# A change to a kernel

A Trainium2 kernel in Tile. Each change is traced through the code before it is run; then its result is given, and at the end why.

## The inputs

From the reference program:

~~~python
D_MODEL = 1024
BATCH = 1
SEQ = 512
DEPTH = 2
DEC_BATCH = 1
DEC_SEQ = 512
PAST_LEN = 128
N_META = 16
N_MIXERS = 2
N_GDN_LAYERS = (DEPTH + 1) // 2
N_MLA_LAYERS = DEPTH // 2
NORM_EPS = 1e-6
GDN_HEADS = 8
GDN_DK = 128
GDN_DV = 256
GDN_CONV = 5
GDN_CHUNK = 64
GDN_QK_WIDTH = GDN_HEADS * GDN_DK
GDN_V_WIDTH = GDN_HEADS * GDN_DV
GDN_CONV_CH = 2 * GDN_QK_WIDTH + GDN_V_WIDTH
GDN_IN = GDN_CONV_CH + GDN_V_WIDTH + 4 * GDN_HEADS
MLA_HEADS = 16
MLA_Q_LORA = 512
MLA_KV_LORA = 256
MLA_NOPE = 128
MLA_ROPE = 64
MLA_DQK = MLA_NOPE + MLA_ROPE
MLA_DV = 128
MLA_V_WIDTH = MLA_HEADS * MLA_DV
MLA_IN = MLA_Q_LORA + MLA_KV_LORA + MLA_ROPE + MLA_V_WIDTH
ROPE_THETA = 10000.0
Q_BLOCK = 128
kernel_name = 'hybrid_gdn_mla_bidir_encoder'
_drawn_inputs = setup_inputs
def setup_inputs(seed: int = 0) -> dict:
    key = jax.random.key(seed)
    ks = jax.random.split(key, 20)
    f32 = jnp.float32
    def nrm(k, shape, scale):
        return jax.random.normal(k, shape, f32) * scale
    def gain(k, shape):
        return 1.0 + 0.02 * jax.random.normal(k, shape, f32)
    dt = jnp.exp(jax.random.uniform(ks[6], (N_GDN_LAYERS, 2, GDN_HEADS), f32,
                                    math.log(0.001), math.log(0.1)))
    dt_bias = dt + jnp.log(-jnp.expm1(-dt))
    a_log = jnp.log(jax.random.uniform(ks[5], (N_GDN_LAYERS, 2, GDN_HEADS), f32, 1.0, 16.0))
    return {
        'x_prompt': nrm(ks[0], (BATCH, SEQ, D_MODEL), 1.0),
        'x_sample': nrm(ks[1], (DEC_BATCH, DEC_SEQ, D_MODEL), 1.0),
        'meta_tokens': nrm(ks[2], (N_META, D_MODEL), 1.0),
        'ln_g': gain(ks[3], (DEPTH, D_MODEL)),
        'gdn_w_in': nrm(ks[4], (N_GDN_LAYERS, D_MODEL, GDN_IN), D_MODEL ** -0.5),
        'gdn_conv_w': nrm(ks[7], (N_GDN_LAYERS, GDN_CONV, GDN_CONV_CH), GDN_CONV ** -0.5),
        'gdn_a_log': a_log,
        'gdn_dt_bias': dt_bias,
        'gdn_o_norm_g': gain(ks[8], (N_GDN_LAYERS, GDN_DV)),
        'gdn_w_out': nrm(ks[9], (N_GDN_LAYERS, GDN_V_WIDTH, D_MODEL), GDN_V_WIDTH ** -0.5),
        'mla_w_in': nrm(ks[10], (N_MLA_LAYERS, D_MODEL, MLA_IN), D_MODEL ** -0.5),
        'mla_q_norm_g': gain(ks[11], (N_MLA_LAYERS, MLA_Q_LORA)),
        'mla_kv_norm_g': gain(ks[12], (N_MLA_LAYERS, MLA_KV_LORA)),
        'mla_w_uq': nrm(ks[13], (N_MLA_LAYERS, MLA_Q_LORA, MLA_HEADS * MLA_DQK), MLA_Q_LORA ** -0.5),
        'mla_w_ukv': nrm(ks[14], (N_MLA_LAYERS, MLA_KV_LORA, MLA_HEADS * (MLA_NOPE + MLA_DV)), MLA_KV_LORA ** -0.5),
        'mla_qk_q_g': gain(ks[15], (N_MLA_LAYERS, MLA_DQK)),
        'mla_qk_k_g': gain(ks[16], (N_MLA_LAYERS, MLA_DQK)),
        'mla_w_out': nrm(ks[17], (N_MLA_LAYERS, MLA_V_WIDTH, D_MODEL), MLA_V_WIDTH ** -0.5),
    }
def setup_inputs(seed=0):
    import zlib
    import numpy as np
    out = dict(_drawn_inputs(seed))
    spreads = {}
    factors = {'ln_g': 3.461,
     'gdn_o_norm_g': 5.683,
     'mla_q_norm_g': 8.0,
     'mla_kv_norm_g': 8.0,
     'mla_qk_q_g': 8.0,
     'mla_qk_k_g': 8.0}
    for name, (base, spread) in spreads.items():
        noise = np.random.default_rng([zlib.crc32(name.encode()), seed]).standard_normal(out[name].shape)
        drawn = base * np.exp(spread * noise) if base else spread * noise
        out[name] = __import__('jax').numpy.asarray(drawn.astype(out[name].dtype))
    for name, factor in factors.items():
        out[name] = (out[name] * factor).astype(out[name].dtype)
    return out
~~~

## The kernel

This version passes the check below. Parts that the changes do not touch are left out, as marked.

~~~python
from contextlib import ExitStack
from itertools import chain
import concourse.bass as bass
import concourse.tile as tile
from concourse import mybir
from concourse._compat import with_exitstack
F32 = mybir.dt.float32
F32R = mybir.dt.float32r
F16 = mybir.dt.float16
AF = mybir.ActivationFunctionType
ALU = mybir.AluOpType
AX = mybir.AxisListType
PSUM = bass.MemoryType.PSUM
DRAM = bass.MemoryType.DRAM
T = 528
NM = 16
EPS = 1e-6
KC = (0, 264)
class Trunk:
    def __init__(self, ctx, tc, ins, outs):
        self.tc, self.nc, self.ins, self.outs = tc, tc.nc, ins, outs
        self.ctx = ctx
        self.cn = ctx.enter_context(tc.tile_pool(name="cn", bufs=1))
        self.dr = ctx.enter_context(tc.tile_pool(name="dr", space=DRAM, bufs=1))
        self.sa = ctx.enter_context(tc.tile_pool(name="sa", bufs=1, reuse_waits="tile"))
        self.n = 0
        self.inner = None
        self.last_mx = self.last_P = None
        self.next_pool(self.BUFS1, self.PBUFS1)
    def next_pool(self, bufs, pbufs):
        if self.inner is not None:
            self.inner.close()
        self.inner = self.ctx.enter_context(ExitStack())
        self.BUFS, self.PBUFS = bufs, pbufs
        self.sb = self.inner.enter_context(self.tc.tile_pool(name="sb", bufs=1, reuse_waits="tile"))
        self.ps = self.inner.enter_context(self.tc.tile_pool(name="ps", space=PSUM, bufs=1, reuse_waits="tile"))
    BUFSA = dict(hnH=1, hnL=1, wraw=3, wh=3, wl=3, acc=4, raw=2)
    BUFS1 = dict(kq=4, kd0=2, kd1=2, kn=3, qe=4, bp=4, ssq=2, vt=2, zs=3, T1=1, X1=1, ms=3,
                 D=2, B=2, Dm=2, Q=1, oa=2, S0=1, S1=1, r=2, ot=1, vH=3, vL=3, osq=2, y=2, ss=4, rs=4, sq=2,
                 beta=2, gg=2, gh=2, gl=2, ex=2, ne=2, gm=2)
    BUFS2 = dict(sqr=2, kss=2, ce=2, rk=2, sqH=1, sqL=1, kH=3, kL=3, qH=3, qL=3, kst=2, zs=3, qs=4, P=2, SQ0=2, SQ1=2, mx=3, sm=3)
    PBUFS2 = dict(pj=2, S=2, tr=1, x=1)
    PBUFS1 = dict(pj=2, tr=2, lv=1, ch0=1, ch1=1, po=1)
    def t(self, tag, shape, dt=F32):
        if tag in self.BUFSA:
            b = self.BUFSA[tag]
            return self.sa.tile(shape, dt, tag=tag, name=tag, bufs=b)
        b = self.BUFS.get(tag, 1)
        return self.sb.tile(shape, dt, tag=tag, name=tag, bufs=b)
    def keep(self, tag, shape, dt=F32):
        return self.cn.tile(shape, dt, tag=tag, name=tag, bufs=1)
    def p(self, tag, shape):
        b = self.PBUFS.get(tag, 1)
        return self.ps.tile(shape, F32, tag=tag, name=tag, bufs=b)
    def d(self, tag, shape, dt=F32):
        self.n += 1
        return self.dr.tile(shape, dt, tag=f"{tag}{self.n}", name=f"{tag}{self.n}")
    def mm3(self, out, a, b, first=True, last=True):
        (ah, al), (bh, bl) = a, b
        mm = self.nc.tensor.matmul
        mm(out, ah, bh, start=first, stop=False)
        mm(out, ah, bl, start=False, stop=False)
        mm(out, al, bh, start=False, stop=last)
    def mm3v(self, out, a, b):
        mm = self.nc.tensor.matmul
        mm(out, a[0], b[0], start=True, stop=False)
        mm(out, a[1], b[0], start=False, stop=False)
        mm(out, a[0], b[1], start=False, stop=True)
    def sub(self, eng, out, a, hi):
        if hi.dtype == F32R:
            hi = hi.bitcast(F32)
        return eng.tensor_tensor(out, a, hi, op=ALU.subtract)
    def rsqrt(self, out, a):
        n = a.shape[0]
        self.nc.gpsimd.tensor_tensor(out, a, self.mhalf[:n, 0:a.shape[1]], op=ALU.pow)
    def setup(self):
        nc, I = self.nc, self.ins
        G = nc.gpsimd
        ones = self.ones = self.keep("ones", [128, 128])
        G.memset(ones, 1.0)
        self.ones_r = self.keep("onesr", [128, 128], F32R)
        nc.vector.tensor_copy(self.ones_r, ones)
        self.mhalf = self.keep("mhalf", [128, 16])
        G.memset(self.mhalf, -0.5)
        self.eps = self.keep("eps", [128, 1])
        G.memset(self.eps, EPS)
        def sel(name, cm, step, base, op, keep=False):
            o = (self.keep if keep else self.t)(name, [128, 128])
            G.affine_select(o, ones, pattern=[[step, 128]], base=base, channel_multiplier=cm, compare_op=op, fill=0.0)
            return o
        self.ident = sel("ident", 1, -1, 0, ALU.is_equal, True)
        le = sel("le", -1, 1, 0, ALU.is_ge)
        ge = sel("ge", 1, -1, 0, ALU.is_ge)
        gt = sel("sq", 1, -1, 0, ALU.is_gt)
        lt = sel("sq", -1, 1, 0, ALU.is_gt)
        self.incl = (le, ge)
        self.strict_r = []
        for nm, m in (("gtr", gt), ("ltr", lt)):
            r = self.t(nm, [128, 128], F32R)
            nc.vector.tensor_copy(r, m)
            self.strict_r.append(r)
        self.strict = tuple(r.bitcast(F32) for r in self.strict_r)
        self.mpair = self.keep("mpair", [16, 2, 16])
        nc.vector.tensor_copy(self.mpair[:, 0], le[0:16, 0:16])
        nc.vector.tensor_copy(self.mpair[:, 1], ge[0:16, 0:16])
        b16 = self.keep("b16", [128, 8])
        G.affine_select(b16, ones[:, 0:8], pattern=[[-16, 8]], base=0, channel_multiplier=1,
                        compare_op=ALU.is_ge, fill=0.0)
        G.affine_select(b16, b16, pattern=[[16, 8]], base=15, channel_multiplier=-1,
                        compare_op=ALU.is_ge, fill=0.0)
        self.par = self.keep("par", [128, 2])
        nc.vector.tensor_reduce(self.par, b16.rearrange("p (a b) -> p b a", b=2), axis=AX.X, op=ALU.add)
        self.two = self.keep("two", [128, 2])
        G.memset(self.two, 0.0)
        for j in range(2):
            G.memset(self.two[64 * j:64 * j + 64, j:j + 1], 1.0)
        self.phalf = self.keep("phalf", [128, 8])
        G.memset(self.phalf, 0.5)
        self.mW = self.t("mW", [80, 192], F32R)
        self.mR = self.t("mR", [80, 256], F32R)
        self.mV = self.t("mV", [80, 256], F32R)
        self.mG = self.t("mG", [80, 2, 2, 16], F32R)
        self.mO = self.t("mO", [80, 256])
        G.memset(self.mO, 0.0)
        for t in (self.mW, self.mR, self.mV, self.mG):
            G.memset(t.bitcast(F32), 0.0)
    def setup_vectors(self):
        nc, I, G = self.nc, self.ins, self.nc.gpsimd
        self.meta = self.d("meta", [48, 128, NM])
        self.E2 = self.t("E2", [128, 8, 2, 16])
        self.T3 = self.t("T3", [128, 8, 2, 32])
        self.XF = [self.t("XF%d" % i, [128, 8, 128]) for i in range(2)]
        for t in [self.E2, self.T3] + self.XF:
# ... lines 134 to 140 left out
        def rows(ap, n):
            nonlocal row
            nc.sync.dma_start(cb[row:row + n], ap)
            row += n
# ... lines 145 to 169 left out
    def gate_vectors(self):
        nc, I = self.nc, self.ins
        self.alog = self.keep("alog", [128, 16])
        nc.sync.dma_start(self.alog, I["gdn_a_log"].rearrange("o d h -> o (d h)").to_broadcast([128, 16]))
        self.dtb = self.keep("dtb", [128, 16])
        nc.sync.dma_start(self.dtb, I["gdn_dt_bias"].rearrange("o d h -> o (d h)").to_broadcast([128, 16]))
        self.nea = self.keep("nea", [128, 16])
        nc.scalar.activation(self.nea, self.alog, AF.Exp)
        nc.vector.tensor_scalar(self.nea, self.nea, -1.0, None, op0=ALU.mult)
    def weights(self, parts, kt, width=128, hk=4):
        nc = self.nc
        res = []
        for k0 in range(0, kt, hk):
# ... lines 183 to 190 left out
            for k in range(hk):
                res.append((wh[:, k], wl[:, k]))
        return res
    def project(self, w, rhs, kt, c0, n, tag="pj", m=128):
        ps = self.p(tag, [m, n])
        for k in range(kt):
            h, l = rhs(k) if callable(rhs) else (rhs[0][:, k], rhs[1][:, k])
            self.mm3(ps, w[k], (h[:, c0:c0 + n], l[:, c0:c0 + n]),
                     first=(k == 0), last=(k == kt - 1))
        return ps
    def columns(self, s):
        return ((NM, 256), (NM + 256, 256)) if s else ((0, 264), (264, 264))
    def tiles(self):
        return [(4, 0, NM)] + [(i, NM + 128 * i, 128) for i in range(4)]
    def load_x(self, s, i, n, tag="B", c=slice(0, 1024)):
        xt = self.t(tag, [128, c.stop - c.start])
        src = self.ins["meta_tokens"] if i == 4 else self.ins["x_prompt" if s == 0 else "x_sample"][0, 128 * i:128 * i + 128]
        self.nc.sync.dma_start(xt[:n], src[:, c])
        return xt
    def l1_norm(self, s):
        nc = self.nc
        hh = self.t("hnH", [128, 8, T], F32R)
        hl = self.t("hnL", [128, 8, T], F32R)
        tiles = self.tiles()[s:]
# ... lines 215 to 217 left out
        for j, (i, c0, n) in enumerate(tiles):
            if j == 2:
                nc.sync.dma_start(lng, self.ins["ln_g"][0:1, :].to_broadcast([128, 1024]))
            if s == 0:
                xs.append(self.load_x(s, i, n, ("B", "D", "B", "D", "kq")[j]))
        for j, (i, c0, n) in enumerate(tiles):
# ... lines 224 to 228 left out
            else:
                xt = [self.load_x(s, i, n, "acc", c) for c in halves]
            sc = self.t("sq", [128, 4])
            ss, rs = sc[:, 0:1], sc[:, 1:2]
            if s == 0:
                junk = self.t("oa", [128, 1024])
                nc.scalar.activation(junk[:n], xs[j][:n], AF.Square, accum_out=ss[:n])
            else:
                s2 = sc[:, 2:4]
                for g, x in enumerate(xt):
                    nc.scalar.activation(hl[:, 4 * g:4 * g + 4, c0:c0 + n], x.rearrange("p (a b) -> p a b", a=4), AF.Square, accum_out=s2[:, g:g + 1])
                nc.vector.tensor_tensor(ss, s2[:, 0:1], s2[:, 1:2], op=ALU.add)
            nc.vector.tensor_scalar(ss[:n], ss[:n], 1.0 / 1024, EPS, op0=ALU.mult, op1=ALU.add)
            self.rsqrt(rs[:n], ss[:n])
            if s == 0:
                nc.vector.scalar_tensor_tensor(xs[j][:n], xs[j][:n], rs[:n], lng[:n], op0=ALU.mult, op1=ALU.mult)
            else:
                for x, c in zip(xt, halves):
                    nc.vector.scalar_tensor_tensor(x, x, rs, lng[:, c], op0=ALU.mult, op1=ALU.mult)
            for g in range(2):
                ps = self.p(("tr", "lv", "tr", "po")[2 * (j % 2) + g] if s == 0 else "tr", [128, 4, n])
# ... lines 250 to 253 left out
            yield
        return hh, hl
    def l1_gates(self, s, hn):
        nc = self.nc
        w = self.weights([(0, self.ins["gdn_w_in"][0, :, 6144:6176])], 8, 32)
        if s == 0:
            self.gate_vectors()
# ... lines 261 to 268 left out
        ps = self.p("tr", [128, 5, 32])
# ... lines 270 to 278 left out
        nc.vector.reciprocal(beta, beta)
        x = self.t("sq", [128, 5, 16])
        nc.vector.tensor_tensor(x, ba[:, :, 16:32], self.dtb.unsqueeze(1).to_broadcast([128, 5, 16]), op=ALU.add)
        a = self.t("sq", [128, 5, 16])
        nc.vector.scalar_tensor_tensor(a, x, -1.0, x, op0=ALU.mult, op1=ALU.min)
        nc.scalar.activation(a, a, AF.Exp)
        nc.scalar.activation(a, a, AF.Ln, bias=1.0)
        gg = self.t("gg", [128, 5, 16])
        nc.vector.scalar_tensor_tensor(gg, x, 0.0, a, op0=ALU.max, op1=ALU.add)
        nc.vector.tensor_tensor(gg, gg, self.nea.unsqueeze(1).to_broadcast([128, 5, 16]), op=ALU.mult)
        gh = self.t("gh", [128, 5, 16], F32R)
        gl = self.t("gl", [128, 5, 16], F32R)
# ... lines 291 to 311 left out
        g["ne"] = ne
        return g
    def project_tokens(self, w, hn, s):
        for c0, n in self.columns(s):
            yield c0, c0 + n, self.project(w, hn, 8, c0, n)
    def conv_silu(self, w, hn, s, u, acc):
        nc = self.nc
        raw = self.t("raw", [128, T + 4])
# ... lines 320 to 335 left out
    def stack(self, dst, src):
        A, V = self.nc.scalar, self.nc.vector
        A.copy(dst[0:16], src)
        A.copy(dst[64:80], src)
        self.sub(V, dst[32:48], src, dst[0:16])
    def split(self, name, src, shape, eng=None):
        h = self.t(name + "H", shape, F32R)
        l = self.t(name + "L", shape, F32R)
        self.nc.scalar.copy(h, src)
        self.sub(eng or self.nc.vector, l, src, h)
        return h, l
    def gdn_front(self, s, h, hn, g, u):
        nc = self.nc
        V, A, G, PE = nc.vector, nc.scalar, nc.gpsimd, nc.tensor
        W = self.ins["gdn_w_in"][0]
# ... lines 351 to 357 left out
        ssq = self.t("ssq", [128, 2, 5])
        G.memset(ssq, 1.0)
        junk = self.t("sq", [128, 128])
        kd = []
        for j in range(2):
# ... lines 363 to 367 left out
            if j == 0:
                for d in range(2):
                    n = 3 + d
                    t = self.t("kd%d" % d, [128, n, 128])
                    V.tensor_tensor(t[:, 0:n], ps[:, 0:n], ex[:, 1, d, 0:n, h].unsqueeze(2).to_broadcast([128, n, 128]), op=ALU.mult)
                    kd.append(t)
            yield
        ps = self.p("tr", [16, 2, 128])
# ... lines 376 to 387 left out
        bp = self.t("bp", [128, 5, 2])
        V.tensor_tensor(bp, g["beta"][:, :, h:16:8], ssq[:, 0].unsqueeze(2).to_broadcast([128, 5, 2]), op=ALU.mult)
        Df = self.t("D", [128, 8, 128])
        D = [Df[:, 0:4], Df[:, 4:8]]
        for d in range(2):
            ps = self.p("tr", [128, 4, 128])
            for j, gg in enumerate((g["gh"], g["gl"])):
                gm = self.t("gm", [128, 4, 128], F32R)
                G.tensor_tensor(gm, self.incl[d].unsqueeze(1).to_broadcast([128, 4, 128]),
                                gg[:, 0:4, 8 * d + h:8 * d + h + 1].to_broadcast([128, 4, 128]), op=ALU.mult)
                PE.matmul(ps, self.strict_r[d], gm, start=(j == 0), stop=(j == 1))
            t = D[d]
# ... lines 400 to 405 left out
        for k, gg in enumerate((g["gh"], g["gl"])):
            V.tensor_tensor(gmm[0:16, k], self.mpair, gg[0:16, 4, h:16:8].unsqueeze(2).to_broadcast([16, 2, 16]), op=ALU.mult)
        ps = self.p("tr", [16, 2, 16])
        for d in range(2):
            PE.matmul(ps[:, d], self.strict_r[d][0:80, 0:16], gmm[:, 0, d], start=True, stop=False)
            PE.matmul(ps[:, d], self.strict_r[d][0:80, 0:16], gmm[:, 1, d], start=False, stop=True)
        Dm = self.t("Dm", [16, 2, 16])
        A.activation(Dm, ps, AF.Exp)
        V.tensor_tensor(Dm, Dm, self.mpair, op=ALU.mult)
        B = self.t("B", [128, 8, 128])
        for tp in range(2):
# ... lines 417 to 429 left out
        at = Df
        ps = self.p("tr", [16, 2, 16])
# ... lines 432 to 446 left out
        Y = self.t("Y", [66, 16, 16])
# ... lines 448 to 450 left out
        for r in range(15):
            m, c = 15 - r, r + 1
            tv = tmp[:, 0:m * c].rearrange("p (a b) -> p a b", a=m)
            V.tensor_tensor(tv, Bl[:, r + 1:16, r:r + 1].to_broadcast([66, m, c]),
                            Y[:, r:r + 1, 0:c].to_broadcast([66, m, c]), op=ALU.mult)
            V.tensor_tensor(Y[:, r + 1:16, 0:c], Y[:, r + 1:16, 0:c], tv, op=ALU.subtract)
        YT = self.t("Bs", [66, 16, 16])
# ... lines 458 to 469 left out
        X1 = self.t("X1", [128, 8, 16])
        for t, src in ((T1, Td), (X1, Xd)):
            nc.sync.dma_start(t, src.rearrange("a b -> (a b)").rearrange("(i p c) -> p i c", i=8, c=16))
        nc.sync.dma_start(ms[:, 32:64].rearrange("p (d c) -> p d c", d=2), Md.rearrange("d (r c) -> r d c", c=16))
        u.update(s=s, h=h, hn=hn, g=g, kq=kq, kd=kd, ms=ms, kn=kn, qe=qe, bp=bp, at=at,
                 B=B, T1=T1, X1=X1)
    def gdn_inverse(self, u):
        nc = self.nc
        V, A, PE = nc.vector, nc.scalar, nc.tensor
        B, T1, X1 = u["B"], u["T1"], u["X1"]
# ... lines 480 to 492 left out
        Q = self.t("Q", [128, 8, 16])
# ... lines 494 to 512 left out
        Q = self.t("Q", [128, 8, 32])
# ... lines 514 to 533 left out
        Q = self.t("Q", [128, 4, 64])
# ... lines 535 to 546 left out
    def gdn_v(self, u):
        nc = self.nc
        V, A, PE = nc.vector, nc.scalar, nc.tensor
        W = self.ins["gdn_w_in"][0]
        h, hn, kn = u["h"], u["hn"], u["kn"]
        vt = u["vt"] = self.t("vt", [128, 5, 256])
        for hf in range(2):
# ... lines 554 to 558 left out
            for i in range(4):
                PE.transpose(ps[:, i], vT[:, NM + 128 * i:NM + 128 * i + 128], self.ident)
            V.tensor_tensor(vt[:, 0:4, c], ps, kn[:, 0:4].unsqueeze(2).to_broadcast([128, 4, 128]), op=ALU.mult)
            ps = self.p("tr", [16, 128])
            PE.transpose(ps, vT[:, 0:NM], self.ident)
            A.activation(vt[0:16, 4, c], ps, AF.Copy, scale=kn[0:16, 4:5])
    def gdn_z(self, u):
        nc = self.nc
        V, A, PE = nc.vector, nc.scalar, nc.tensor
        W = self.ins["gdn_w_in"][0]
# ... lines 569 to 583 left out
    def gdn_scan(self, u, yd, pend):
        nc = self.nc
        V, A, PE = nc.vector, nc.scalar, nc.tensor
        h, g, kq, kd, ms, qe, bp, at, XF, vt, zs = (
            u[k] for k in ("h", "g", "kq", "kd", "ms", "qe", "bp", "at", "XF", "vt", "zs"))
# ... lines 589 to 591 left out
        def out(i):
            c0, n = at_tile[i]
            sq = self.mO if i == 4 else self.t("osq", [128, 256])
            m = 80 if i == 4 else 128
            ss = self.t("ss", [128, 1])
            A.activation(sq[:n], oa[:n, i], AF.Square, accum_out=ss[:n])
            V.tensor_scalar(ss[:n], ss[:n], 1.0 / 256, qe[:n, i:i + 1], op0=ALU.mult, op1=ALU.add)
            rs = self.t("rs", [128, 1])
            self.rsqrt(rs[:n], ss[:n])
            A.activation(sq[:n], oa[:n, i], AF.Copy, scale=rs[:n])
            ps = self.p("po", [128, 2, m])
            for hf in range(2):
                PE.transpose(ps[:, hf], sq[:m, 128 * hf:128 * hf + 128], self.ident[:m, :m])
            y = self.t("y", [128, 2, 128])
            V.tensor_tensor(y[:, :, 0:n], ps[:, :, 0:n], zs[:, :, c0:c0 + n], op=ALU.mult)
            nc.sync.dma_start(yv[:, :, c0:c0 + n], y[:, :, 0:n])
        oa = self.t("oa", [128, 5, 256])
        G = nc.gpsimd
        at2, kd2 = [], []
        for d in range(2):
            n = 3 + d
            for nm, src, m, res in (("kd", kd[d], n, kd2), ("at", at[:, 4 * d:4 * d + 4], 4, at2)):
                hi = self.t("%sH%d" % (nm, d), [128, m, 128], F32R)
                lo = self.t("%sL%d" % (nm, d), [128, m, 128], F32R)
                A.copy(hi[:, 0:m], src[:, 0:m])
                self.sub(G, lo[:, 0:m], src[:, 0:m], hi[:, 0:m])
                res.append((hi, lo))
        mW, mR, mV = self.mW, self.mR, self.mV
# ... lines 620 to 623 left out
        S = [self.t("S%d" % d, [128, 256]) for d in range(2)]
        order = ([4, 0, 1, 2, 3], [3, 2, 1, 0, 4])
        for k in range(5):
            for d in range(2):
# ... lines 628 to 644 left out
                else:
                    PE.matmul(pc[:n, 1], XF[:, 4 * d + i], r, start=True, stop=True)
                    vH = self.t("vH", [128, 256], F32R)
                    vL = self.t("vL", [128, 256], F32R)
                    A.activation(vH, pc[:, 1], AF.Copy, scale=b)
                    V.scalar_tensor_tensor(vL, pc[:, 1], b, vH.bitcast(F32), op0=ALU.mult, op1=ALU.subtract)
                po = self.p("po", [128, 2, 256])
                if k > 0:
                    PE.matmul(po[:n, 0], kq[:, 1, sl], S[d], start=True, stop=True)
                if k < 4:
                    if i == 4:
                        PE.matmul(pc[:, 0], mW[:, 64:192], mV, start=True, stop=True)
                    else:
                        self.mm3v(pc[:, 0], [x[:, i] for x in kd2[d]], (vH, vL))
                    if k == 0:
                        A.copy(S[d], pc[:, 0])
# ... lines 661 to 664 left out
                else:
                    self.mm3v(po[:, 1], [x[:, i] for x in at2[d]], (vH, vL))
                e = ex[:n, 0, d, i, h:h + 1]
                if k == 0:
                    A.copy(oa[:n, i], po[:n, 1])
                else:
                    t = self.t("ot", [128, 256])[:n] if i in seen else oa[:n, i]
                    A.copy(t, po[:n, 1])
                    V.scalar_tensor_tensor(t, po[:n, 0], e, t, op0=ALU.mult, op1=ALU.add)
                    if i in seen:
                        G.tensor_tensor(oa[:n, i], oa[:n, i], t, op=ALU.add)
                seen.add(i)
                yield
# ... lines 678 to 681 left out
    def pri(self, gen, off):
        while off:
            with self.tc.high_priority(offset=off):
                try:
                    next(gen)
                except StopIteration as e:
                    return e.value
            yield
        return (yield from gen)
    def out_transpose_x(self, s, hd):
        nc = self.nc
        for i, c0, n in self.tiles():
            for g in range(2):
                xt = self.load_x(s, i, n, "acc", slice(512 * g, 512 * g + 512))
                ps = self.p("tr", [128, 4, n])
                for k in range(4):
                    nc.tensor.transpose(ps[:, k], xt[:n, 128 * k:128 * k + 128], self.ident[:n, :n])
                ev = self.t("acc", [128, 4, n])
                nc.scalar.copy(ev, ps)
                nc.sync.dma_start(hd[4 * g:4 * g + 4, :, c0:c0 + n].rearrange("k p c -> p k c"), ev)
            yield
    def out_proj(self, yd, W, src, dst, q0, chunk, tags, finish=None, gain=None, rt=("raw",)):
        nc = self.nc
        ncol = T - q0
        for half in range(2):
# ... lines 707 to 726 left out
            for m in range(8):
                w = self.weights([(0, W[1024 * half:1024 * half + 1024, 128 * m:128 * m + 128])], 8)
                r = self.t(rt[(8 * half + m) % len(rt)], [128, T])
                nc.sync.dma_start(r[:, 0:ncol], src[m, :, q0:T] if half == 0 else dst[m])
                for c0 in range(0, ncol, chunk):
                    ps = self.project(w, yy, 8, c0, chunk)
                    nc.vector.tensor_tensor(r[:, c0:c0 + chunk], r[:, c0:c0 + chunk], ps, op=ALU.add)
                if half == 1 and finish is not None:
                    finish(m, r)
                else:
                    nc.sync.dma_start(dst[m], r[:, 0:ncol])
                yield
    def token_norm(self, dst, rsd, pss, tags):
        nc = self.nc
        def f(m, r):
            nc.sync.dma_start(dst[m], r[:, 0:T])
            sq = self.t("acc", [128, T])
            nc.scalar.activation(sq, r[:, 0:T], AF.Square)
            hl = [self.t(t, [128, T], F32R) for t in tags] if len(tags) == 2 else self.t(tags[0], [128, 2, T], F32R)
            hl = hl if len(tags) == 2 else [hl[:, 0], hl[:, 1]]
            nc.scalar.copy(hl[0], sq)
            self.sub(nc.vector, hl[1], sq, hl[0])
            for c, c0 in enumerate(KC):
                self.colsum(pss[c], hl, c0, 264, m == 0, m == 7)
            if m == 7:
                rs = self.t("acc", [128, T])
                for c, c0 in enumerate(KC):
                    nc.vector.tensor_scalar(rs[:, c0:c0 + 264], pss[c], 1.0 / 1024, EPS, op0=ALU.mult, op1=ALU.add)
                self.ln_rsqrt(rs)
                nc.sync.dma_start(rsd, rs[0:1])
        return f
    def ln_rsqrt(self, x):
        self.nc.scalar.activation(x, x, AF.Ln)
        self.nc.scalar.activation(x, x, AF.Exp, scale=-0.5)
    def l2_setup(self, rc, rs):
        nc = self.nc
        self.rc = self.t("rc", [128, T])
        self.rs_ = self.t("rsn", [128, T])
        nc.sync.dma_start(self.rc, rc)
        nc.sync.dma_start(self.rs_, rs)
        self.pst = [self.t("pst%d" % i, [80, 512], F32R) for i in range(2)]
        self.vst = [self.t("vst%d" % i, [80, 256], F32R) for i in range(2)]
        self.RL = [[self.t("RL%d%d" % (b, j), [128, 512], F32R) for j in range(2)] for b in range(2)]
        for t in self.pst + self.vst + self.RL[0] + self.RL[1]:
            nc.gpsimd.memset(t.bitcast(F32), 0.0)
    def swap(self, dst, src, c):
        for a, b in ((0, 32), (32, 0), (64, 96), (96, 64)):
            self.nc.sync.dma_start(dst[a:a + 32, 0:c], src[b:b + 32, 0:c])
    def colsum(self, ps, hl, c0, n, first, last):
        mm = self.nc.tensor.matmul
        mm(ps, self.ones_r, hl[0][:, c0:c0 + n], start=first, stop=False)
        mm(ps, self.ones_r, hl[1][:, c0:c0 + n], start=False, stop=last)
    def l2_prep(self, s, hd, rsd, out):
        nc = self.nc
        V, A, G, PE = nc.vector, nc.scalar, nc.gpsimd, nc.tensor
        W = self.ins["mla_w_in"][0]
        rs = self.t("acc", [128, T])
        nc.sync.dma_start(rs, rsd.to_broadcast([128, T]))
        hh = self.t("h2H", [128, 8, T], F32R)
        hl = self.t("h2L", [128, 8, T], F32R)
        for k in range(8):
            h1 = self.t("acc", [128, T])
            nc.sync.dma_start(h1, hd[k])
            V.scalar_tensor_tensor(h1, h1, self.ln2[:, k:k + 1], rs, op0=ALU.mult, op1=ALU.mult)
            A.copy(hh[:, k], h1)
            self.sub(V, hl[:, k], h1, hh[:, k])
        hn = (hh, hl)
        yield
        ckv = oh, ol = self.t("ckvH", [128, 2, T], F32R), self.t("ckvL", [128, 2, T], F32R)
        pss = [self.p(t, [128, 264]) for t in ("x", "tr")]
        for j in range(2):
            w = self.weights([(0, W[:, 512 + 128 * j:640 + 128 * j])], 8)
            for c, c0 in enumerate(KC):
                cs = slice(c0, c0 + 264)
                ps = self.project(w, hn, 8, c0, 264)
                A.copy(oh[:, j, cs], ps)
                self.sub(V, ol[:, j, cs], ps, oh[:, j, cs])
                sq = self.t("raw", [128, 264])
                A.activation(sq, ps, AF.Square)
                self.colsum(pss[c], self.split("sq", sq, [128, 264]), 0, 264, j == 0, j == 1)
        rs = self.t("acc", [128, T])
        for c, c0 in enumerate(KC):
            V.tensor_scalar(rs[:, c0:c0 + 264], pss[c], 1.0 / 256, EPS, op0=ALU.mult, op1=ALU.add)
        self.ln_rsqrt(rs)
        for j in range(2):
            x = self.t("acc", [128, T])
            G.tensor_tensor(x, oh[:, j].bitcast(F32), ol[:, j].bitcast(F32), op=ALU.add)
            V.scalar_tensor_tensor(x, x, self.ckvg[:, j:j + 1], rs, op0=ALU.mult, op1=ALU.mult)
            A.copy(oh[:, j], x)
            self.sub(V, ol[:, j], x, oh[:, j])
# ... lines 817 to 824 left out
        ps = self.p("x", [88, 6])
# ... lines 826 to 828 left out
        V.tensor_scalar(kss, ps, 1.0 / 192, EPS, op0=ALU.mult, op1=ALU.add)
        sw = self.t("acc", [128, T])
        self.swap(sw, kpg, T)
        kpr = self.t("kpr", [128, T])
        V.tensor_tensor(kpr, kpg, self.rc, op=ALU.mult)
        V.tensor_tensor(sw, sw, self.rs_, op=ALU.mult)
        V.tensor_tensor(kpr, kpr, sw, op=ALU.add)
        yield
        cq = self.t("cqH", [128, 4, 512], F32R), self.t("cqL", [128, 4, 512], F32R)
        sm = self.t("sqr", [128, 512])
        for j in range(4):
            w = self.weights([(0, W[:, 128 * j:128 * j + 128])], 8)
            ps = self.project(w, hn, 8, NM, 512)
            gj = self.cqg[:, j:j + 1]
            A.activation(cq[0][:, j], ps, AF.Copy, scale=gj)
            sq = self.t("raw", [128, 512]) if j else sm
            A.activation(sq, ps, AF.Square)
            V.scalar_tensor_tensor(cq[1][:, j], ps, gj, cq[0][:, j].bitcast(F32), op0=ALU.mult, op1=ALU.subtract)
            if j:
                G.tensor_tensor(sm, sm, sq, op=ALU.add)
            if j < 3:
                yield
        ps = self.p("x", [128, 4])
        for i in range(4):
            PE.matmul(ps[:, i:i + 1], sm[:, 128 * i:128 * i + 128], self.ones[:, 0:1], start=True, stop=True)
        ce = self.t("ce", [128, 4])
        V.tensor_scalar(ce, ps, 192 * EPS / 512, 192 * EPS * EPS, op0=ALU.mult, op1=ALU.add)
        out.update(ce=ce, hn=hn, ckv=ckv, cq=cq, kpr=kpr, kss=kss)
        yield
    def pair(self, s, hp, c, yd):
        return dict(s=s, hp=hp, c=c, yd=yd, hs=(2 * hp, 2 * hp + 1), q={}, qs={}, k={}, kst={}, zs={})
    SIDES = [(slice(64 * j, 64 * j + 64), slice(64 - 64 * j, 128 - 64 * j)) for j in range(2)]
    def pair_qrope(self, u):
        nc = self.nc
        V, A, G, PE = nc.vector, nc.scalar, nc.gpsimd, nc.tensor
        UQ, cq, hs = self.ins["mla_w_uq"][0], u["c"]["cq"], u["hs"]
        w = self.weights([(64 * j, UQ[:, 192 * h + 128:192 * h + 192]) for j, h in enumerate(hs)], 4)
        ps = self.project(w, cq, 4, 0, 512)
        qg = self.t("acc", [128, 512])
        A.activation(qg, ps, AF.Copy, scale=self.qrg)
        sqr = self.t("sqr", [128, 512])
        A.activation(sqr, ps, AF.Square)
        sw = self.t("acc", [128, 512])
        self.swap(sw, qg, 512)
        G.tensor_tensor(qg, qg, self.rc[:, NM:T], op=ALU.mult)
        G.tensor_tensor(sw, sw, self.rs_[:, NM:T], op=ALU.mult)
        V.tensor_tensor(qg, qg, sw, op=ALU.add)
        RL = self.RL[u["hp"] % 2]
        SQ = [self.t("SQ%d" % j, [128, 512], F32R) for j in range(2)]
        for j, (o, nn) in enumerate(self.SIDES):
            A.copy(SQ[j][o], qg[o])
            nc.sync.dma_start(SQ[j][nn].bitcast(F32), SQ[j][o].bitcast(F32))
            self.sub(V, RL[j][o], qg[o], SQ[j][o])
        u.update(sqr=sqr, RL=RL, SQ=SQ)
    def pair_k(self, u):
        nc = self.nc
        V, A, G, PE = nc.vector, nc.scalar, nc.gpsimd, nc.tensor
        UKV, c, hs = self.ins["mla_w_ukv"][0], u["c"], u["hs"]
        ckv = c["ckv"]
        kr = u["kr"] = self.t("kr", [128, 2, T])
        rk = self.t("rk", [88, 2, 6])
        kk = self.t("sqH", [128, T])
        sq = self.t("raw", [128, T])
        for j, h in enumerate(hs):
            w = self.weights([(0, UKV[:, 256 * h:256 * h + 128])], 2, hk=2)
            for c0 in KC:
                ps = self.project(w, ckv, 2, c0, 264)
                A.copy(kr[:, j, c0:c0 + 264], ps)
            o, nn = self.SIDES[j]
            A.activation(kk[o], kr[nn, j], AF.Square)
            A.activation(sq[o], kr[o, j], AF.Square)
            G.tensor_tensor(kk[o], kk[o], sq[o], op=ALU.add)
        ps = self.p("pj", [88, 6, 2])
        for i in range(6):
            PE.matmul(ps[:, i], kk[:, 88 * i:88 * i + 88], self.two, start=True, stop=True)
        V.scalar_tensor_tensor(rk, ps.rearrange("p i j -> p j i"), 1.0 / 192, c["kss"].unsqueeze(1).to_broadcast([88, 2, 6]), op0=ALU.mult, op1=ALU.add)
        rf = rk.rearrange("p j i -> p (j i)")
        self.rsqrt(rf, rf)
        rkd = self.d("rkd", [2, T])
        nc.sync.dma_start(rkd.rearrange("j (i p) -> p j i", p=88), rk)
        rs = u["rs"] = self.t("rs2", [128, 2, T])
        nc.sync.dma_start(rs, rkd.rearrange("j t -> (j t)").unsqueeze(0).to_broadcast([128, 2 * T]).rearrange("p (j t) -> p j t", j=2))
    def pair_q(self, u, j):
        nc = self.nc
        V, A, G, PE = nc.vector, nc.scalar, nc.gpsimd, nc.tensor
        UQ, cq, sqr, h = self.ins["mla_w_uq"][0], u["c"]["cq"], u["sqr"], u["hs"][j]
        o = self.SIDES[j][0]
        w = self.weights([(0, UQ[:, 192 * h:192 * h + 128])], 4)
        ps = self.project(w, cq, 4, 0, 512)
        qH = self.t("qH", [128, 512], F32R)
        qL = self.t("qL", [128, 512], F32R)
        A.activation(qH, ps, AF.Copy, scale=self.qkg)
        sq = self.t("raw", [128, 512])
        A.activation(sq, ps, AF.Square)
        V.scalar_tensor_tensor(qL, ps, self.qkg, qH.bitcast(F32), op0=ALU.mult, op1=ALU.subtract)
        u["q"][j] = qH, qL
        G.tensor_tensor(sqr[o], sqr[o], sq[o], op=ALU.add)
        V.tensor_tensor(sqr[o], sqr[o], sq[self.SIDES[j][1]], op=ALU.add)
        if j == 0:
            return
        ps = self.p("x", [128, 4, 2])
        for i in range(4):
            PE.matmul(ps[:, i], sqr[:, 128 * i:128 * i + 128], self.two, start=True, stop=True)
        t = self.t("qs", [128, 4, 2])
        V.tensor_tensor(t, ps, u["c"]["ce"].unsqueeze(2).to_broadcast([128, 4, 2]), op=ALU.add)
        tf = t.rearrange("p a b -> p (a b)")
        self.rsqrt(tf, tf)
        u["qs"] = [t[:, :, j] for j in range(2)]
    def pair_v(self, u):
        nc = self.nc
        V, A, G, PE = nc.vector, nc.scalar, nc.gpsimd, nc.tensor
        UKV, ckv, hs, hp = self.ins["mla_w_ukv"][0], u["c"]["ckv"], u["hs"], u["hp"]
        w = self.weights([(128 * j, UKV[:, 256 * h + 128:256 * h + 256]) for j, h in enumerate(hs)], 2, width=256, hk=2)
        VH, VL = self.V2[hp % 2, 0], self.V2[hp % 2, 1]
        for tp in range(2):
            ps = self.p("pj", [128, 2, 256])
            for a in range(2):
                t0 = NM + 128 * (2 * tp + a)
                for k in range(2):
                    self.mm3(ps[:, a], (ckv[0][:, k, t0:t0 + 128], ckv[1][:, k, t0:t0 + 128]), w[k], first=(k == 0), last=(k == 1))
            A.copy(VH[:, 2 * tp:2 * tp + 2], ps)
            self.sub(V, VL[:, 2 * tp:2 * tp + 2], ps, VH[:, 2 * tp:2 * tp + 2])
        ps = self.p("pj", [16, 256])
        for k in range(2):
            self.mm3(ps, (ckv[0][:, k, 0:NM], ckv[1][:, k, 0:NM]), w[k], first=(k == 0), last=(k == 1))
        vst = self.vst[hp % 2]
        A.copy(vst[0:16], ps)
# ... lines 956 to 958 left out
    def pair_knorm(self, u, j):
        nc = self.nc
        V, A, G, PE = nc.vector, nc.scalar, nc.gpsimd, nc.tensor
        c, kr, rs = u["c"], u["kr"], u["rs"]
        o, nn = self.SIDES[j]
        V.tensor_tensor(kr[:, j], kr[:, j], rs[:, j], op=ALU.mult)
        u["k"][j] = self.split("k", kr[:, j], [128, T])
        kp = self.t("acc", [128, T])
        G.tensor_tensor(kp, c["kpr"], rs[:, j], op=ALU.mult)
        kst = self.t("kst", [128, T], F32R)
        A.copy(kst, kp)
        self.sub(V, kst[nn], kp[nn], kst[nn])
        u["kst"][j] = kst
    def pair_z(self, u, j):
        nc = self.nc
        V, A, G, PE = nc.vector, nc.scalar, nc.gpsimd, nc.tensor
        W, hn, h = self.ins["mla_w_in"][0], u["c"]["hn"], u["hs"][j]
        w = self.weights([(0, W[:, 832 + 128 * h:960 + 128 * h])], 8)
        ps = self.project(w, hn, 8, NM, 512)
        zs = u["zs"][j] = self.t("zs", [128, 512])
        A.activation(zs, ps, AF.Tanh, scale=0.5)
        V.scalar_tensor_tensor(zs, zs, 1.0, ps, op0=ALU.add, op1=ALU.mult)
    def pair_scores(self, u, j, qt):
        nc = self.nc
        V, A, G, PE = nc.vector, nc.scalar, nc.gpsimd, nc.tensor
# ... lines 984 to 986 left out
        S = self.p("S", [128, 2, 512])
        for ci, c0 in enumerate(KC):
            kc = slice(c0, c0 + 264)
            so = S[:, ci, 0:264]
            self.mm3(so, (qH[:, cs], qL[:, cs]), (kH[:, kc], kL[:, kc]), last=False)
            PE.matmul(so, SQ[j][:, cs], kst[:, kc], start=False, stop=False)
            PE.matmul(so, RL[j][:, cs], kst[:, kc], start=False, stop=True)
# ... lines 994 to 997 left out
        P = self.t("P", [128, 2, 264])
# ... lines 999 to 1001 left out
        P = P.rearrange("p a b -> p (a b)")
        V.tensor_scalar(P, P, sm, None, op0=ALU.mult)
        u["SP"] = S, P
    def pair_out(self, u, j, qt, S, P):
        nc = self.nc
        V, A, G, PE = nc.vector, nc.scalar, nc.gpsimd, nc.tensor
# ... lines 1008 to 1016 left out
        PTH, PTL = self.PT[qt // 2]
# ... lines 1018 to 1023 left out
        if qt % 2 == 0:
            return
        po = self.p("x", [128, 256])
        h2 = slice(128 * qt - 128, 128 * qt + 128)
        for kt_ in range(4):
            self.mm3(po, (VH[:, kt_, vc], VL[:, kt_, vc]), (PTH[:, kt_], PTL[:, kt_]), first=(kt_ == 0), last=False)
        PE.matmul(po, vst[:, vc], pst[:, h2], start=False, stop=True)
        V.scalar_tensor_tensor(zs[:, h2], po, 0.5, zs[:, h2], op0=ALU.mult, op1=ALU.mult)
        if qt == 3:
            nc.sync.dma_start(u["yd"][u["hs"][j]], zs)
    def run(self, rc, rs):
        nc, I = self.nc, self.ins
        self.setup()
        y1 = [self.d("y1", [16, 128, T]) for _ in range(2)]
# ... lines 1038 to 1040 left out
        def drain(g):
            for _ in g:
                pass
        U = [dict(s=s, h=h) for s, h in units]
        cur = {}
        def front(i):
            s, h = units[i]
            if h == 0:
                cur["hn"] = yield from self.l1_norm(s)
                cur["g"] = self.l1_gates(s, cur["hn"])
                if s == 0:
                    self.setup_vectors()
                yield
            U[i]["hn"] = cur["hn"]
            yield from self.gdn_front(s, h, cur["hn"], cur["g"], U[i])
        def get(f, i):
            return f(i) if i < 16 else iter(())
        v, z, inv = (lambda i: self.gdn_v(U[i])), (lambda i: self.gdn_z(U[i])), (lambda i: self.gdn_inverse(U[i]))
        for f in (front(0), front(1), self.pri(inv(0), 1000), v(0), z(0)):
            drain(f)
        tL1 = ("kq", "kq", "kq", "B", "B", "zs", "vt", "oa")
        tA, tC = ("hnH", "hnL"), ("h2H", "h2L")
        rsd = [self.d("rsd", [1, T]) for _ in range(2)]
# ... lines 1064 to 1067 left out
        def l1_pss():
            pss[0] += [self.p("tr", [128, 264]) for _ in range(2)]
            return
            yield
        pend = []
# ... lines 1073 to 1098 left out
        self.next_pool(self.BUFS2, self.PBUFS2)
        self.l2_setup(rc, rs)
        y2 = [self.d("y2", [16, 128, 512]) for _ in range(2)]
        hq = [self.d("hq", [8, 128, 512]) for _ in range(2)]
        ctx = [{}, {}]
        units = [self.pair(s, p, ctx[s], y2[s]) for s in range(2) for p in range(8)]
        def head(u):
# ... lines 1106 to 1116 left out
            self.pair_q(u, 1)
            with ExitStack() as behind:
                for x in [self.last_wl] + ([self.last_mx, self.last_P] if self.last_mx is not None else []):
                    behind.enter_context(self.tc.issue_after(x.ins))
                self.pair_knorm(u, 0)
                self.pair_knorm(u, 1)
# ... lines 1123 to 1128 left out
        def finish(s):
            ov = self.outs[s][0].rearrange("(t p) c -> p t c", p=128)
            def f(m, r):
                ps = self.p("tr", [128, 4, 128])
                for i in range(4):
                    nc.tensor.transpose(ps[:, i], r[:, 128 * i:128 * i + 128], self.ident)
                o = self.t("P", [128, 4, 128])
                nc.scalar.copy(o, ps)
                nc.sync.dma_start(ov[:, :, 128 * m:128 * m + 128], o)
            return f
        ends = [self.out_proj(y2[s], I["mla_w_out"][0], h1[s], hq[s], NM, 512, [tC, tA], finish(s)) for s in range(2)]
        fill = chain(self.l2_prep(0, h1[0], rsd[0], ctx[0]), head(units[0]))
        S = self.p("S", [128, 2, 512])
# ... lines 1142 to 1152 left out
        for i, u in enumerate(units):
# ... lines 1154 to 1159 left out
            for n in range(8):
# ... lines 1161 to 1166 left out
                S, P = u["SP"]
# ... lines 1168 to 1177 left out
@with_exitstack
def hybrid_trunk_kernel(ctx: ExitStack, tc: tile.TileContext, ins, rope_cos, rope_sin, outs):
    Trunk(ctx, tc, ins, outs).run(rope_cos, rope_sin)
_INS = ["x_prompt", "x_sample", "meta_tokens", "ln_g", "gdn_w_in", "gdn_conv_w", "gdn_a_log", "gdn_dt_bias",
        "gdn_o_norm_g", "gdn_w_out", "mla_w_in", "mla_q_norm_g", "mla_kv_norm_g", "mla_w_uq", "mla_w_ukv",
        "mla_qk_q_g", "mla_qk_k_g", "mla_w_out"]
_OUTS = [((1, 512, 1024), "float32"), ((1, 512, 1024), "float32")]
def _rope_tables():
    import numpy as np
    inv = np.power(10000.0, -np.arange(0, 64, 2, dtype=np.float64) / 64).astype(np.float32)
    ang = (np.arange(T, dtype=np.float32)[:, None] * inv[None]).astype(np.float32).astype(np.float64)
    c, s = np.cos(ang).T, np.sin(ang).T
    cos = np.concatenate([c, c, c, c], 0).astype(np.float32)
    sin = np.concatenate([-s, s, -s, s], 0).astype(np.float32)
    return np.ascontiguousarray(cos), np.ascontiguousarray(sin)
def kernel(**inputs):
    import numpy as _np
# ... lines 1195 to 1201 left out
    for name, a in [(n, inputs[n]) for n in _INS] + [("rope_cos", cos), ("rope_sin", sin)]:
        a = _np.ascontiguousarray(a)
        arrays[f"in_{name}_dram"] = a
        args[name] = nc.dram_tensor(f"in_{name}_dram", a.shape, _mybir.dt.from_np(a.dtype), kind="ExternalInput").ap()
    outs = []
    for i, (shape, dtype) in enumerate(_OUTS):
        dt = _mybir.dt.from_np(_np.dtype(dtype))
        outs.append(nc.dram_tensor(f"out_{i}_dram", shape, dt, kind="ExternalOutput").ap())
    with _tile.TileContext(nc, schedule_with_timeline_sim=True) as tc:
        hybrid_trunk_kernel(tc, args, args["rope_cos"], args["rope_sin"], outs)
    r = _run(nc, [arrays], core_ids=[0])
    return tuple(r.results[0][f"out_{i}_dram"] for i in range(len(_OUTS)))
~~~

## The check

Each version is built for the chip and then run in the instruction-level simulator with its race detector on. The run must end, and the outputs must be finite and agree with the reference within bounds. A version can fail by a data race, a semaphore race, a deadlock, NaN or inf, wrong values, a read of memory that it has not written, or a refusal by the build. The simulator fills memory that was never written with NaN and refuses most reads of bytes that still belong to an earlier tile. Tile gives a tile its slot at its first write; tiles of one tag take their slots in the order in which the code first writes them, while other ready work may be reordered; a deadlock over slots is found when the kernel is built. The race detector takes semaphore waits and drains, with what follows from them, as order. Queue order serves between TensorE's matmuls and transposes, except in the row-tile case below; on another engine it does not order a compute instruction's write after an earlier compute instruction's read, whatever the distance. It also counts as data races, when nothing orders them, two engines on one PSUM bank and 32-partition quadrant, reads included; two matmuls from different row tiles of one tiling mode into one bank and quadrant; and two Pool instructions in which different Q7 cores both read or both write the same 16 partitions, the cores being counted from each operand's start partition. A wait on an engine's compute instruction covers its earlier compute instructions. Most reads of SBUF or PSUM bytes last written under another tensor's name are refused, padding included.

## Change 1, to the kernel above

~~~diff
--- before.py
+++ after.py
@@ -36,7 +36,7 @@
         self.ps = self.inner.enter_context(self.tc.tile_pool(name="ps", space=PSUM, bufs=1, reuse_waits="tile"))
     BUFSA = dict(hnH=1, hnL=1, wraw=3, wh=3, wl=3, acc=4, raw=2)
     BUFS1 = dict(kq=4, kd0=2, kd1=2, kn=3, qe=4, bp=4, ssq=2, vt=2, zs=3, T1=1, X1=1, ms=3,
-                 D=2, B=2, Dm=2, Q=1, oa=2, S0=1, S1=1, r=2, ot=1, vH=3, vL=3, osq=2, y=2, ss=4, rs=4, sq=2,
+                 D=2, B=2, Dm=2, Q=1, oa=2, S0=1, S1=1, r=2, ot=1, vH=3, vL=3, osq=2, y=2, ss=4, rs=4, sq=1,
                  beta=2, gg=2, gh=2, gl=2, ex=2, ne=2, gm=2)
     BUFS2 = dict(sqr=2, kss=2, ce=2, rk=2, sqH=1, sqL=1, kH=3, kL=3, qH=3, qL=3, kst=2, zs=3, qs=4, P=2, SQ0=2, SQ1=2, mx=3, sm=3)
     PBUFS2 = dict(pj=2, S=2, tr=1, x=1)
@@ -91,7 +91,7 @@
         self.ident = sel("ident", 1, -1, 0, ALU.is_equal, True)
         le = sel("le", -1, 1, 0, ALU.is_ge)
         ge = sel("ge", 1, -1, 0, ALU.is_ge)
-        gt = sel("sq", 1, -1, 0, ALU.is_gt)
+        gt = sel("ot", 1, -1, 0, ALU.is_gt)
         lt = sel("sq", -1, 1, 0, ALU.is_gt)
         self.incl = (le, ge)
         self.strict_r = []
~~~

### Trace

1. The diff, hunk by hunk.
 - Hunk 1: in `BUFS1`, `sq=2` becomes `sq=1`. This touches tag "sq" of SBUF pool `sb`, in the first phase only. No PSUM bank, shape or index changes.
 - Hunk 2: in `setup`, `gt = sel("sq", ...)` becomes `gt = sel("ot", ...)`. The [128,128] F32 mask `gt` moves to tag "ot", which has `ot=1`. `lt` stays on "sq".

2. Which slot count applies? `t` looks first in `BUFSA`, which has no "sq" or "ot". It then uses `self.BUFS.get(tag, 1)`. `__init__` calls `next_pool(self.BUFS1, self.PBUFS1)`, and `BUFS2` arrives only in the later `next_pool`. So all of `setup`, `l1_norm`, `l1_gates` and `gdn_front` run with one "sq" slot.

3. Setup masks. `gt` is written by `G.affine_select` into "ot" and `lt` into "sq". Both are live until the loop `for nm, m in (("gtr", gt), ("ltr", lt))` copies them with `nc.vector.tensor_copy(r, m)`. Would one "sq" slot have blocked here? With both masks on "sq", `lt` would wait for the release of `gt`, whose only reader is the first copy, traced after the write of `lt` but not dependent on it. With `gt` on "ot" the question is gone: each mask is the first tenant of its slot.

4. "ot" tenancy. The other printed user is `self.t("ot", [128, 256])[:n]` in `gdn_scan`. The slot takes the larger size, 1024 bytes per partition, and `gt` needs 512, so the slot does not grow. `gt` is read last by the copy into "gtr", so its release depends on nothing in the scan. The scan's tile is first written by `A.copy(t, po[:n, 1])` on [:n] and read on the same [:n]. Closed by that copy. SBUF use falls by one "sq" slot, so space is no concern.

5. `l1_norm`, first unit, five tiles. Each trip makes `sc = self.t("sq", [128, 4])`, holding `ss` and `rs`. Trip 0 writes `ss` through `accum_out`, computes `rs` and uses it in `scalar_tensor_tensor(xs[j][:n], ...)`. Nothing printed in trip 1 is needed for that. Trip 1's first write waits for the release of trip 0's `sc`; the middle and last trips repeat this. The result is serial but progresses. In the s == 1 branch, `s2 = sc[:, 2:4]` is part of the same tile, so no second slot is wanted.

6. `gdn_front` has `junk = self.t("sq", [128, 128])`, a single tile. Some of its uses are left out, so nothing further is claimed for it.

7. `l1_gates` has two "sq" tiles in consecutive printed lines. The order is:
 - `x = self.t("sq", [128, 5, 16])`, first written by `tensor_tensor(x, ba[:, :, 16:32], ...)`.
 - `a = self.t("sq", [128, 5, 16])`, first written by `scalar_tensor_tensor(a, x, -1.0, x, op0=ALU.mult, op1=ALU.min)`.
 - `activation(a, a, AF.Exp)`, then `activation(a, a, AF.Ln, bias=1.0)`.
 - `scalar_tensor_tensor(gg, x, 0.0, a, op0=ALU.max, op1=ALU.add)`, which reads both `x` and `a`.

 Can `a` take the only slot? `x` occupies it from its first write. Its release depends on all of its accessors, and the `gg` instruction is one of them. With two slots, `a` took the other. With one, the first write of `a` waits for the release of `x`.

8. Following that wait: release of `x` needs `gg`; `gg` reads `a` after Ln; Ln needs Exp; Exp needs the first write of `a`; that write needs the release of `x`. The cycle closes on itself. Could reordering break it? Every link but the slot is a data dependence, and the slot order is the code order, `x` before `a`. Even the first write of `a` itself reads `x`, so it is itself an accessor that must finish before `x` is released. `x` and `a` are separate tiles, not views, so no alias removes the wait.

9. Is the line reached? `front(0)` has h == 0, so it runs `self.l1_norm(s)` and then `self.l1_gates(s, cur["hn"])`, and `drain` exhausts it. Lines 261 to 268 and 270 to 278 of `l1_gates` are left out, but the run from `reciprocal` to `gg` is printed whole and holds the entire cycle.

10. Weighing. The mask move to "ot" is sound. `l1_norm` only loses overlap. The cycle in `l1_gates` is certain on every schedule and is a deadlock over slots, found while the kernel is being built and so before any data access could go wrong. The forecast is a deadlock on tag "sq", with `a` waiting for `x`.

Verdict before the run: it deadlocks (chance of passing: 2 in 100).

### Result

The version deadlocked.

~~~text
DeadlockException: Deadlock detected!
Tile raw_711 (needed by I-712, InstMemset from kernel.py::320) is waiting for a slot of tag 'raw' (without tag= or offset=, a tile's tag is its name) of pool 'sa' (bufs=2); all of that tag's slots are held by raw_401, raw_476.
Tile Y_958 (needed by I-959, InstMemset from kernel.py::448) is waiting for a slot of tag 'Y' (without tag= or offset=, a tile's tag is its name) of pool 'sb' (bufs=1); all of that tag's slots are held by Y_648.
Tile ssq_1713 (needed by I-1714, InstMemset from kernel.py::359) is waiting for a slot of tag 'ssq' (without tag= or offset=, a tile's tag is its name) of pool 'sb' (bufs=2); all of that tag's slots are held by ssq_539, ssq_849.
Tile sq_323 (needed by I-324, InstTensorScalarPtr from kernel.py::283) is waiting for a slot of tag 'sq' (without tag= or offset=, a tile's tag is its name) of pool 'sb' (bufs=1); all of that tag's slots are held by sq_321.
Tile pj_789 (needed by I-790, InstMatmult from kernel.py::61) is waiting for a slot of tag 'pj' (without tag= or offset=, a tile's tag is its name) of pool 'ps' (bufs=2); all of that tag's slots are held by pj_714, pj_740.
Tile wh_1175 (needed by I-1177, InstTensorCopy from kernel.py::189) is waiting for a slot of tag 'wh' (without tag= or offset=, a tile's tag is its name) of pool 'sa' (bufs=3); all of that tag's slots are held by wh_1169, wh_776, wh_782.
Tile wraw_1338 (needed by I-1339, InstDMACopy from kernel.py::186) is waiting for a slot of tag 'wraw' (without tag= or offset=, a tile's tag is its name) of pool 'sa' (bufs=3); all of that tag's slots are held by wraw_1173, wraw_1252, wraw_1258.
If the tiles on a line above must be live at the same time, raise bufs= for their tag or give some of them another tag.
  line 1210, in kernel: with _tile.TileContext(nc, schedule_with_timeline_sim=True) as tc:
~~~

## Trying a fix

Step 7 found it, and step 8 closed the cycle: `sq_323` is `a`, whose first write at line 283 waits for the one "sq" slot held by `sq_321`, which is `x`. The setting `sq=1` did it. The scratch `a` can live in the "gg" tile.

~~~diff
--- before.py
+++ after.py
@@ -280,9 +280,9 @@
         x = self.t("sq", [128, 5, 16])
         nc.vector.tensor_tensor(x, ba[:, :, 16:32], self.dtb.unsqueeze(1).to_broadcast([128, 5, 16]), op=ALU.add)
-        a = self.t("sq", [128, 5, 16])
+        a = self.t("gg", [128, 5, 16])
         nc.vector.scalar_tensor_tensor(a, x, -1.0, x, op0=ALU.mult, op1=ALU.min)
         nc.scalar.activation(a, a, AF.Exp)
         nc.scalar.activation(a, a, AF.Ln, bias=1.0)
-        gg = self.t("gg", [128, 5, 16])
+        gg = a
         nc.vector.scalar_tensor_tensor(gg, x, 0.0, a, op0=ALU.max, op1=ALU.add)
         nc.vector.tensor_tensor(gg, gg, self.nea.unsqueeze(1).to_broadcast([128, 5, 16]), op=ALU.mult)
~~~

Only `x` now takes "sq" in these lines, so its slot is released after `gg` is computed. The final `scalar_tensor_tensor` reads and writes the same elements in place, which is elementwise safe. One "gg" tile per call still fits `gg=2`, and no space is added. The printed `sc` tiles have short lives. The remaining risk is a left-out line that makes a second "sq" tile while `junk` in `gdn_front` is still in use. Chance of passing: 85 in 100.

The patched version passed the check.

The run confirms that the deadlock is gone and that no other "sq" pair blocks the build; the patched version was not run on a chip. The patch cures the fault and keeps both hunks, `sq=1` included. It gives up only the separate tile for `a`, whose values the last `scalar_tensor_tensor` overwrites after their last use. The move of `gt` to "ot" was not tested alone. No other printed place needs mending.

## Why change 1 failed

The deciding rule is that a tile takes its slot at its first write and keeps it until all its accessors are done. The check's text states the first half, and the message, which shows the slot still held, bears out the second. The same `l1_gates` lines stand in the kernel before the change, where `sq=2` gave `a` a slot of its own.

On a chip. The build stops while the instructions are being ordered, so no program exists and nothing reaches a chip.

The trace in hindsight. Steps 7 and 8 decided it: they found two live tiles of one single-slot tag and followed the wait back to itself.

One wording in step 7 is false: "two "sq" tiles in consecutive printed lines". The `tensor_tensor(x, ba[:, :, 16:32], ...)` line stands between the two `self.t("sq", ...)` lines. The cycle is unaffected.

The sizes in step 4 recount correctly: 128 times 4 is 512 bytes and 256 times 4 is 1024.

Steps 5 and 6 rested partly on left-out lines of `l1_norm` and `gdn_front`. The patched version passed with `sq=1`, so neither the `sc` tiles nor `junk` forms a second cycle, left-out lines included. The pass also agrees with steps 3 and 4 on the mask in "ot", though it did not test that move apart from the rest. The trace named no second fault, and the run showed none.

To carry over. When a change lowers a tag's `bufs`, look in every function that uses the tag for more of its tiles live at once than the new count gives slots. With one slot, that includes two tiles where the second's first write reads the first or a later instruction reads both.
